# A change to a kernel

A Trainium2 kernel in raw Bass. Each change is traced through the code before it is run; then its result is given, and at the end why.

## The inputs

From the reference program:

~~~python
D_MODEL = 1024
BATCH = 1
SEQ = 1024
DEPTH = 1
ML_H = 4
ML_HD = D_MODEL // 8
ML_W = ML_H * ML_HD
ML_CONV = 4
ML_CHUNK = 64
ATT_H = 8
ATT_KV = 2
ATT_HD = 64
ATT_W = ATT_H * ATT_HD
WINDOW = 128
ATT_BLOCK = WINDOW
ROPE_THETA = 10000.0
MIX_W = ML_W + ATT_W
IN_COLS = 4 * ML_W + 2 * ML_H + ATT_W + 2 * ATT_KV * ATT_HD
D_FF = 2816
FFN_CONV = 3
N_MOD = 6
RMS_EPS = 1e-6
HEAD_DIM = 64
N_Q_HEADS = 8
N_KV_HEADS = 2
Q_PER_KV = N_Q_HEADS // N_KV_HEADS
ATTN_WIDTH = N_Q_HEADS * HEAD_DIM
KV_WIDTH = N_KV_HEADS * HEAD_DIM
ROPE_PAIRS = HEAD_DIM // 4
Q_BLOCK = 128
POOL_WINDOWS = (2, 4, 8, 16)
N_POOL_GROUPS = len(POOL_WINDOWS)
POOL_WIDTH = D_MODEL - ATTN_WIDTH
POOL_GROUP_DIM = POOL_WIDTH // N_POOL_GROUPS
MIX_WIDTH = ATTN_WIDTH + POOL_WIDTH
IN_WIDTH = ATTN_WIDTH + 2 * KV_WIDTH + POOL_WIDTH
D_FF_2 = ((8 * D_MODEL // 3 + 255) // 256) * 256
GRID_W = 64
EPS = 1e-6
_drawn_inputs = setup_inputs
def setup_inputs(seed=0):
    out = dict(first_inputs(seed))
    for name, value in second_inputs(seed + 1).items():
        if name != "x":
            out[name + "_2"] = value
    return out
def setup_inputs(seed=0):
    import zlib
    import numpy as np
    out = dict(_drawn_inputs(seed))
    spreads = {}
    factors = {'pre_mix_g': 3.751,
     'ml_conv_b': 8.0,
     'ml_i_b': 200.0,
     'ml_norm_g': 7.46,
     'attn_sinks': 8.0,
     'attn_norm_g': 4.042,
     'post_mix_g': 3.787,
     'pre_ffn_g': 2.773,
     'ffn_conv_b': 6.994,
     'post_ffn_g': 3.962,
     'norm1_g_2': 2.774,
     'q_norm_g_2': 8.0,
     'k_norm_g_2': 8.0,
     'pool_b_2': 6.442,
     'pool_scale_2': 3.127,
     'norm2_g_2': 7.709}
    for name, (base, spread) in spreads.items():
        noise = np.random.default_rng([zlib.crc32(name.encode()), seed]).standard_normal(out[name].shape)
        drawn = base * np.exp(spread * noise) if base else spread * noise
        out[name] = __import__('jax').numpy.asarray(drawn.astype(out[name].dtype))
    for name, factor in factors.items():
        out[name] = (out[name] * factor).astype(out[name].dtype)
    return out
~~~

## The kernel

This version passes the check below. Parts that the changes do not touch are left out, as marked.

~~~python
import math
from contextlib import ExitStack
import concourse.bass as bass
from concourse import mybir
F32 = mybir.dt.float32
F32R = mybir.dt.float32r
ALU = mybir.AluOpType
ACT = mybir.ActivationFunctionType
AX = mybir.AxisListType
P = 128
D = 1024
T = 1024
DK = D // P
NB = T // P
HALF = 512
FF = 2816
FT = FF // P
# ... lines 18 to 55 left out
    def half(self, mul=1, add=0):
        return At(self.off // 2, self.i, self.per // 2).val(mul, add)
# ... lines 58 to 69 left out
        self.eng, self.sem, self.n, self.box = eng, sem, start[0], start
# ... lines 71 to 74 left out
    def wait(self, back=0):
# ... lines 76 to 80 left out
def block_kernel(nc, a, out):
    ctx = ExitStack()
    with ctx:
# ... lines 84 to 86 left out
        def sem(name):
            if name not in sems:
                sems[name] = cleared.pop() if cleared else ctx.enter_context(nc.semaphore(name))
            return sems[name]
# ... lines 91 to 101 left out
        identF = sb("identF", [P, P])
# ... lines 103 to 146 left out
        ps = [ctx.enter_context(nc.psum_tensor(f"ps{i}", [P, T], F32)) for i in range(4)]
        up, down = ps[0:2], ps[2:4]
# ... lines 149 to 174 left out
        def split_hi_half(act, w, part, gate, n, done):
            cols_ = slice(part * HALF, (part + 1) * HALF)
# ... lines 177 to 183 left out
        def split_lo_half(dve, w, part, ready, n, done):
            cols_ = slice(part * HALF, (part + 1) * HALF)
# ... lines 186 to 238 left out
        def half(h):
            return slice(h * HALF, (h + 1) * HALF)
# ... lines 241 to 295 left out
        xt = ar(0, DK, T)
# ... lines 297 to 374 left out
            def pe(self, pe):
                if self.rounds == 2:
                    for k in range(DK):
                        pe.wait_ge(self.sq_done, k + 1)
                        sum_squares(self.sums[1], cbuf[:, k % 2, :], k == 0, k == DK - 1).then_inc(self.sum_done, 1)
# ... lines 380 to 418 left out
        with nc.Block("setup") as block:
# ... lines 420 to 472 left out
            def _(pe):
# ... lines 474 to 482 left out
                def turn(k):
                    if k >= 2:
                        pe.wait_ge(x_copied, k - 1)
                    for b in range(NB):
                        if k == 0 and b % 4 == 0:
                            pe.wait_ge(s_x[b // 4], 16)
                        mm = nc.tensor.transpose(down[k % 2][:, b * P:(b + 1) * P], xin[:, b, k * P:(k + 1) * P],
                                                 identF[:, :])
                    mm.then_inc(x_turned, 1)
# ... lines 492 to 734 left out
        LATE = len(late_row)
# ... lines 736 to 923 left out
        def in_dve(dve):
# ... lines 925 to 971 left out
            for t in range(N_IN):
# ... lines 973 to 997 left out
                for m in late_at(t):
# ... lines 999 to 1004 left out
                    add_ada_row(late_acc[seg % 2], late_row[m % LATE], k).then_inc(late_added, 1)
                for seg in late_closed(t - 2):
                    dve.wait_ge(late_reduced, seg + 1)
                    modulate(ADA_FIRST + seg, down[1][:, seg * DK:(seg + 1) * DK]).then_inc(late_done, 1)
# ... lines 1009 to 1015 left out
        def in_pool(pool):
# ... lines 1017 to 1022 left out
            def query(n):
                t = n + 2
                c, hi = cbuf[:, t % 4, :], query_hi_of[n % 2]
                pool.wait_ge(query_hi, n + 1)
                nc.gpsimd.tensor_tensor(c.bitcast(F32R), c, hi.bitcast(F32), ALU.subtract).then_inc(query_lo, 1)
# ... lines 1028 to 1076 left out
        c_turned, c_tokens, c_weights, c_values, c_gain = (
            sem("chunk_" + x) for x in ("turned", "tokens", "weights", "values", "gains"))
# ... lines 1079 to 1138 left out
        def chunk_act(act, keys):
            def tokens(c):
# ... lines 1141 to 1146 left out
                nc.scalar.activation(value_tok[c % 2][:, :, 0:P], ps_v, ACT.Copy).then_inc(c_tokens, 1)
# ... lines 1148 to 1171 left out
        def chunk_pe(pe, keys):
            def turn(c):
                if c:
                    pe.wait_ge(c_tokens, c)
                    pe.wait_ge(c_weights, c)
                for h in range(ML_H):
                    if c == 0:
                        pe.wait_ge(up_free, N_IN - 1 + h)
                    nc.tensor.transpose(ps_k[:, h, :], qk[:, 4 + h, tok(c)], identF[:, :])
                    nc.tensor.transpose(ps_v[:, h, :], vt[:, h, tok(c)], identF[:, :])
                    mm = nc.tensor.matmul(ps_s[:, h, :], qk[:, 4 + h, tok(c)], qk[:, h, tok(c)], start=True, stop=True)
                mm.then_inc(c_turned, 1)
# ... lines 1184 to 1312 left out
        def attention(name, full, stage, ka, va, mix=None, following=None):
# ... lines 1314 to 1345 left out
            class Keys:
                def act_key(self, act, g, r):
                    nc.scalar.activation(khh[64 * r:64 * r + 64, g, pad:kn], ka[64 * g:64 * g + 64, :],
                                         ACT.Copy).then_inc(S["keys"], 1)
# ... lines 1350 to 1352 left out
                def turned(self):
                    return down[0][:, :].rearrange("p (c g d) -> p c g d", g=2, d=64)
                def act_values(self, act):
                    act.wait_ge(S["vturned"], 1)
                    nc.scalar.activation(vall[:, pad // P:, :, 64:128], self.turned(), ACT.Copy).then_inc(S["vhi"], 1)
# ... lines 1358 to 1377 left out
                def pe(self, pe):
                    for c in range(NB):
                        mm = nc.tensor.transpose(down[0][:, c * P:(c + 1) * P], va[:, c * P:(c + 1) * P], identF[:, :])
                    mm.then_inc(S["vturned"], 1)
# ... lines 1382 to 1430 left out
            def side(gr):
# ... lines 1432 to 1434 left out
            with nc.Block(name) as block:
# ... lines 1436 to 1499 left out
                def _(act):
# ... lines 1501 to 1518 left out
                    def body(n, more):
                        for e in range(per_n):
# ... lines 1521 to 1529 left out
                            for h in range(2):
                                act.wait_ge(S["turned"], u.val(2, h + 1))
                                nc.scalar.activation(half_of(pths[(e // units) % 2], e, h), half_src(h),
                                                     ACT.Copy).then_inc(S["p_hi"], 1)
# ... lines 1534 to 1550 left out
                    def copy_out(gr):
                        act.wait_ge(S["pv"], gr.val(add=1))
                        ge(act, S["out"], gr)
                        nc.scalar.activation(otmp[0:64, :], ps_o[side(gr)][64:128, :], ACT.Copy).then_inc(S["out_copy"], 1)
# ... lines 1555 to 1560 left out
                def _(pe):
# ... lines 1562 to 1590 left out
                    def turn(n, e):
                        u, sl = unit(n, e), e % 2
                        pe.wait_ge(S["scaled"], u.val(add=1))
                        for h in range(2):
                            ge(pe, S["p_lo"], At(2 * u.off + h, u.i, 2 * u.per), -1)
                            for k in range(4):
                                src = prob[sl][:, (4 * h + k) * P:(4 * h + k + 1) * P] if full else \
                                    prob[sl][:, k * wk + h * P:k * wk + (h + 1) * P]
                                mm = nc.tensor.transpose(ps_t[:, (4 * h + k) * P:(4 * h + k + 1) * P], src,
                                                         identF[:, :])
                            mm.then_inc(S["turned"], 1)
                    def values(gr, g, last, keys=range(nkc)):
# ... lines 1603 to 1608 left out
                        for k in keys:
                            if full:
                                v = vall[:, k, g, :]
                                nc.tensor.matmul(o_, v, pths[g][:, k, :], start=(k == 0), stop=False,
                                                 skip_group_check=True)
# ... lines 1614 to 1636 left out
                    def body(n, more):
                        for e in range(per_n):
# ... lines 1639 to 1653 left out
                            if group_under(n, e) is not None:
                                if full:
                                    part = e % units
# ... lines 1657 to 1769 left out
            def pe(self, pe):
                in_pe(pe)
                self.last_turn = chunk_pe(pe, self.keys)
                pe.wait_ge(c_scaled, NB)
# ... lines 1774 to 1781 left out
        class Mix:
# ... lines 1783 to 1801 left out
            def pool_add(self, pool, pair, h=0):
                total = self.square_of(h, 2 * pair)
                pool.wait_ge(self.squared, 4 * h + 2 * pair + 2)
                nc.gpsimd.tensor_tensor(total, total, self.square_of(h, 2 * pair + 1), ALU.add).then_inc(self.added, 1)
# ... lines 1806 to 1808 left out
            def pe_sum(self, pe, h):
                for pair in range(2):
                    pe.wait_ge(self.added, 2 * h + pair + 1)
# ... lines 1812 to 1847 left out
            def act(self, act):
                def hi(h, j):
                    act.wait_ge(self.product, 4 * h + j - 3)
                    nc.scalar.activation(hhi[:, j, half(h)], qa[:, j - 4, half(h)], ACT.Copy).then_inc(self.op_hi, 1)
                nc.scalar.activation(hhi[:, 3, :], self.tile(3), ACT.Copy).then_inc(self.op_hi, 1)
# ... lines 1853 to 1886 left out
        class OutProjection:
# ... lines 1888 to 1892 left out
            def sp(self, sp):
                sp.wait_ge(self.lead.op_lo, self.lead.lows)
                sp.dma_start(xt, x_park).then_inc(self.back, 16)
                for t in range(4, DK + 4):
                    load(sp, At(self.base + t), tile_source(At(self.base + t)))
            def pe(self, pe):
                norm, base = self.norm, self.base
                self.lead.pe_pair(pe, base, self.u0)
                for t in (2, 3):
                    pe.wait_ge(up_free, self.u0 + t + 1)
                    product(pe, up[t % 2], At(base + t))
                for i in range(4):
                    if i < 2:
                        pe.wait_ge(up_free, self.u0 + 4 + i + 1)
                    pe.wait_ge(lo_done, base + 4 + i + 1 + RAW)
                    product_half(quad[i], base + 4 + i, 0).then_inc(self.first_half, 1)
                product_half(quad[0], base + 4, 1, range(0, 4))
                norm.pe_sums(pe, 0, 0)
                product_half(quad[0], base + 4, 1, range(4, DK)).then_inc(used, 1)
                for i in (1, 2):
                    product_half(quad[i], base + 4 + i, 1).then_inc(used, 1)
                product_half(quad[3], base + 7, 1, range(0, 5))
                if norm.rounds == 2:
                    norm.pe_sums(pe, 1, 0)
                product_half(quad[3], base + 7, 1, range(5, DK)).then_inc(used, 1)
# ... lines 1918 to 1995 left out
        def feed_forward(name, base, y, conv_gelu, lead, norm, tail=None, next_w=None, finish=None):
# ... lines 1997 to 2000 left out
            if tail:
                B = {x: sem(f"{name}_tail_{x}") for x in ("sum", "added", "early_hi", "early_lo")}
            else:
                B = {x: sem(f"{name}_tail_{x}") for x in ("sum", "added")}
# ... lines 2005 to 2018 left out
            def tail_add(dve, n):
                fo, tok = n % DK, half(n // DK)
                dve.wait_ge(B["sum"], n + 1)
                nc.vector.tensor_tensor(y[:, fo, tok], y[:, fo, tok], tail_bank(n), ALU.add).then_inc(B["added"], 1)
# ... lines 2023 to 2070 left out
            def pe_program(pe):
# ... lines 2072 to 2084 left out
                def last_products():
# ... lines 2086 to 2088 left out
                    for n in range(2 * DK):
# ... lines 2090 to 2092 left out
                        else:
                            pe.wait_ge(B["added"], n - 3)
# ... lines 2095 to 2101 left out
                        if n == DK + 1:
                            pe.wait_ge(up_free, u0 + 4 * groups)
                            pe.wait_ge(B["added"], DK)
                        if DK + 1 <= n < DK + 5:
                            finish.pe(pe, n - DK - 1)
                    pe.wait_ge(B["added"], 2 * DK)
                    for b in range(NB // 2, NB):
                        finish.pe(pe, b)
                def tail_products():
                    rows = tail_rows()
                    def part(n, r, ending):
# ... lines 2113 to 2121 left out
                    def bank_free(n):
# ... lines 2123 to 2126 left out
                        elif n < DK + 4:
                            pe.wait_ge(B["added"], n - 7)
                        else:
                            pe.wait_ge(B["added"], n - 3)
# ... lines 2131 to 2145 left out
                    for n in range(DK, 2 * DK):
# ... lines 2147 to 2152 left out
                        else:
                            part(n, 3, False).then_inc(used, 4)
# ... lines 2155 to 2181 left out
            def act_program(act):
# ... lines 2183 to 2202 left out
                def pair_hi(g, k):
                    p = pair_no(g, k // 2)
                    act.wait_ge(F["prod"], p.val(add=1))
                    nc.scalar.activation(hidhi[:, p.off % 4, :], cb(p, 1), ACT.Copy).then_inc(F["phi"], 1)
# ... lines 2207 to 2226 left out
                def tail_operands():
                    nc.scalar.preload_act_table_set(LN_EXP)
                    act.wait_ge(F["plo"], FT)
                    def squares(h, k):
                        act.wait_ge(B["added"], h * DK + k + 1)
# ... lines 2232 to 2266 left out
            def dve_program(dve):
# ... lines 2268 to 2301 left out
                def add_down(g, rows, fos=range(DK)):
                    for fo in fos:
                        if fo == DK - 1:
                            dve.wait_ge(used, rows[1].val(add=1 + RING))
# ... lines 2306 to 2320 left out
                def middle(g):
                    rows = [tile_no(g, 4), tile_no(g, 5)]
# ... lines 2323 to 2342 left out
                def tail_operands():
                    g, rows = At(groups - 1), tail_rows()
# ... lines 2345 to 2353 left out
                    def add(n):
                        if n == 2 * DK - 1:
                            dve.wait_ge(used, next_w + RING)
                            nc.vector.tensor_tensor(y[:, DK - 1, half(1)], y[:, DK - 1, half(1)], tail_bank(n), ALU.add)\
                              .then_inc(B["added"], 1)
# ... lines 2359 to 2414 left out
        norm1_2 = HalfNorm("norm1_2", xt, lambda k: par_col("norm1_g_2", k), None, 0, y=y_ff, y_gain=lambda k: coef_col(3, k),
                           x_in=x_back, x_back=x_back2,
# ... lines 2417 to 2500 left out
        tables, squared, summed, logs, roots, normed, turned, stepped, q_hi, q_lo, passed = (
# ... lines 2502 to 2506 left out
        class SecondInput:
# ... lines 2508 to 2539 left out
            def rotate(self, pe, n):
# ... lines 2541 to 2546 left out
                mm.then_inc(turned, 1)
            def pe(self, pe):
                ffn1.pe(pe)
                norm1_2.pe_quad(pe, T_IN2, ffn1.early)
                for t in range(4, N_IN2):
                    pe.wait_ge(up_free, in2_base + t + 1)
                    w, acc = At(t + T_IN2), up[t % 2]
                    if t < 6:
                        product(pe, acc, w)
                        if t == 4:
                            self.head_sums(pe, 0)
                        else:
                            self.rotate(pe, 0)
                    else:
                        n = t - 5
                        between = {2: lambda n=n: self.head_sums(pe, n), 6: lambda n=n: self.rotate(pe, n)}
                        if t == 9:
                            between[7] = lambda: self.keys.pe(pe)
                        product_by_tiles(pe, acc, w, between, passed if t == 9 else None)
                pe.wait_ge(up_free, in2_base + 8 + 3)
# ... lines 2567 to 2581 left out
            def query_hi(self, act, j):
# ... lines 2583 to 2586 left out
                nc.scalar.activation(self.hi_part(j).bitcast(F32R), self.row_of(5 + j), ACT.Copy).then_inc(q_hi, 1)
            def act(self, act):
                ffn1.act(act)
                act.wait_ge(norm1_2.parked, 32)
                for t in range(N_IN2):
# ... lines 2592 to 2607 left out
                    if t in POOLED2:
# ... lines 2609 to 2615 left out
                        nc.scalar.activation(pool_u[:, g, :], acc, ACT.Copy).then_inc(up_free, 1)
                        act.wait_ge(up_free, in2_base + t + 3)
                        act.sem_inc(pooling.given, 1)
                    else:
                        nc.scalar.activation(self.row_of(t), acc, ACT.Copy).then_inc(up_free, 1)
# ... lines 2621 to 2634 left out
            def head_norm(self, dve, n):
                row = self.row_of(ROPED2[n])
# ... lines 2637 to 2639 left out
            def rope(self, dve, n):
                row = self.row_of(ROPED2[n])
                if n == 0:
                    dve.wait_ge(tables, 32)
                dve.wait_ge(turned, n + 1)
                nc.vector.tensor_tensor(turned_sin2, turned_sin2, sin_t, ALU.mult).then_inc(stepped, 1)
                nc.vector.tensor_tensor(row, row, cos_t, ALU.mult).then_inc(stepped, 1)
                dve.wait_ge(stepped, 3 * n + 2)
                nc.vector.tensor_tensor(row, row, turned_sin2, ALU.add).then_inc(stepped, 1)
            def query_lo(self, dve, j):
                row = self.row_of(5 + j)
                dve.wait_ge(q_hi, j + 1)
                nc.vector.tensor_tensor(row.bitcast(F32R), row, self.hi_part(j), ALU.subtract).then_inc(q_lo, 1)
# ... lines 2653 to 2694 left out
        class Operands:
# ... lines 2696 to 2700 left out
            def hi(self, act, j):
# ... lines 2702 to 2705 left out
                nc.scalar.activation(hhi[:, j, :], self.tile(j), ACT.Copy).then_inc(self.op_hi, 1)
# ... lines 2707 to 2747 left out
        class SecondNorm(HalfNorm):
            def park(self, sp):
                for h in range(2):
# ... lines 2751 to 2755 left out
                    sp.dma_start(x_park[:, :, half(h)], xt[:, :, half(h)]).then_inc(self.parked, 16)
# ... lines 2757 to 2836 left out
        class SplitFeedForward:
            PAIRS = FT
            Q = FT // 2
# ... lines 2840 to 2844 left out
            UNITS = 7 * Q
            def __init__(self, name, base, y, lead, norm, gate_w, val_w, v0, down_w, finish):
                self.base, self.y, self.lead, self.norm, self.finish = base, y, lead, norm, finish
                self.gate_w, self.val_w, self.v0, self.down_w = gate_w, val_w, v0, down_w
                self.F = {x: sem(f"{name}_{x}") for x in (
                    "raw0", "raw1", "wsum", "whi", "wlo", "tsum", "thi", "tlo", "mm", "gate", "first", "copied", "summed", "hsum",
                    "stored", "dload", "dsum", "dstored", "unit0", "unit1", "unit2", "unit3", "hi", "lo", "mm2",
                    "taken", "added", "xadd", "x_in")}
                self.early = None
                over_hi, over_lo = (v[:, :].rearrange("p (k t) -> p k t", t=T) for v in (chunk_work, lead_work))
                self.th, self.tl, self.x_in = sum_hi, sum_lo, over_hi
# ... lines 2856 to 2859 left out
                self.even, self.odd = (v.rearrange("p (a c) -> p a c", a=2)
# ... lines 2861 to 2867 left out
            def wh(self, e):
                return whi[:, (self.base + e // 2) % RING, half(e % 2)]
            def wl(self, e):
                return wlo[:, (self.base + e // 2) % RING, half(e % 2)]
# ... lines 2872 to 2877 left out
            def bank(self, j, z):
                b = (up, down)[j % 2]
# ... lines 2880 to 2884 left out
            def copied(self, eng, n, what):
                eng.wait_ge(self.F["copied"], 4 * n + {"c1": 1, "c7": 2, "c11": 3, "g2": 4}[what])
# ... lines 2887 to 2890 left out
            def added(self, eng, i, n):
                eng.wait_ge(self.F["added"], 4 * (i - 1) + n + 1)
# ... lines 2893 to 2897 left out
                return range(at, at + 1 + extra.get(j, 0))
            def down_slot(self, u):
                return u % 7
            def m_slot(self, u):
                at, h = ((4, 1), (0, 1), (0, 0), (4, 0))[u % 8 // 2]
                k = at + 2 * (u % 2)
                return self.tl[:, k, half(h)], self.tl[:, k + 1, half(h)]
# ... lines 2905 to 2911 stand in the diff
                else:
                    eng.wait_ge(self.F["mm2"], self.multiplied2(u - 8))
            def w_free(self, eng, u):
                if u < 7:
                    eng.wait_ge(self.F["mm"], 7 * (self.PAIRS - 3) + u + 1)
                else:
                    eng.wait_ge(self.F["mm2"], self.multiplied2(u - 7))
            def ends_at(self, u):
                i, q = divmod(u - 7, self.Q)
                return i if q == self.Q - 1 else None
            def row(self, n, h):
                return self.y[:, n, half(h)]
            def out_bank(self, side, n):
                return side[n // 2][:, half(n % 2)]
            def load_pair(self, sp, j):
                s = self.F["raw" + str(j % 2)]
                for t, (w, v0) in enumerate(((self.gate_w, 0), (self.val_w, self.v0))):
                    dst = self.tile_of(j, t).rearrange("p (k c) -> p k c", k=DK)
                    sp.dma_start(dst, columns(w, At(j), v0)).then_inc(s, 16)
            def store_hidden(self, sp, q):
# ... lines 2932 to 2937 left out
                for i, v in ((0, he[:, 1, :]), (1, ho[:, 1, :]), (2, ho[:, 0, :])):
                    sp.dma_start(hid_blocks[i, q], v).then_inc(F["stored"], 16)
                sp.wait_ge(F["hsum"], 4 * q + 4)
                for i, v in ((3, self.tb[0]), (4, self.tb[1]), (5, self.tb[2]), (6, he[:, 0, :])):
                    sp.dma_start(hid_blocks[i, q], v).then_inc(F["stored"], 16)
            def load_down_rows(self, sp, s):
# ... lines 2944 to 2948 left out
                for r, dst in ((2 * q, self.even), (2 * q + 1, self.odd)):
                    src = self.down_w[0][r * P:(r + 1) * P, :].rearrange("p (a c) -> p a c", a=2)[:, :, c0:c0 + 256]
                    sp.dma_start(dst, src).then_inc(self.F["dload"], 16)
            def store_down_sums(self, sp, s):
                q, c0 = s // 2, 256 * (s % 2)
                sp.wait_ge(self.F["dsum"], 4 * s + 4)
                for i, v in ((0, self.even), (2, self.odd)):
                    dst = down_sums[i:i + 2, q, :, c0:c0 + 256].rearrange("a p c -> p a c")
                    sp.dma_start(dst, v).then_inc(self.F["dstored"], 16)
            def load_unit(self, sp, u):
                F, (i, q) = self.F, divmod(u, self.Q)
                kind, at, block = self.DOWN[i]
                if u >= 4:
                    sp.wait_ge(F["lo"], 2 * (u - 4) + 2)
# ... lines 2963 to 2969 left out
            def sp(self, sp):
# ... lines 2971 to 2990 left out
                sp.wait_ge(F["dstored"], 32 * 2 * self.Q)
                sp.wait_ge(F["stored"], 112 * (self.Q - 1))
                for u in range(self.UNITS):
                    if u == 7:
                        self.store_hidden(sp, self.Q - 1)
                    if u == self.Q - 1:
                        sp.wait_ge(F["stored"], 112 * self.Q)
                    self.load_unit(sp, u)
                    if u == self.Q - 1:
                        sp.wait_ge(F["mm"], 7 * (self.PAIRS - 2))
                        sp.dma_start(self.x_in, x_park).then_inc(F["x_in"], 16)
                self.finish.sp(sp)
            def pe_pair(self, pe, j):
                F, n = self.F, j - 2
                for e in range(7):
                    z = (0, 1, 2, 0, 1, 2, 3)[e]
                    pe.wait_ge(F["wlo"], 7 * n + e + 1)
                    if e == 0:
                        if n < 2:
                            pe.wait_ge(F["gate"], n + 1)
                        else:
                            self.copied(pe, n - 2, "c11")
                    elif e == 1 and n >= 2:
                        self.summed(pe, n - 2, "u4")
                    elif e == 2:
# ... lines 3016 to 3019 left out
                    elif e == 3:
                        self.copied(pe, n, "c1")
                    elif e == 4:
                        self.summed(pe, n, "u2")
                    elif e == 5:
                        self.copied(pe, n, "c7")
                    elif e == 6 and n >= 2:
                        self.summed(pe, n - 2, "c12")
                    o, hi, lo = self.bank(j, z), self.wh(e), self.wl(e)
                    fresh = e in (0, 1, 2, 6)
                    for k in range(4):
                        if n == 0 and e in self.T_OF:
                            pe.wait_ge(F["tlo"], self.T_SPLITS.index((self.T_OF[e], k)) + 1)
                        ws = slice(k * P, (k + 1) * P)
                        mhi, mlo = self.operand(e, k)
                        nc.tensor.matmul(o, hi[:, ws], mhi, start=fresh and k == 0, stop=False, skip_group_check=True)
                        nc.tensor.matmul(o, hi[:, ws], mlo, start=False, stop=False, skip_group_check=True)
                        mm = nc.tensor.matmul(o, lo[:, ws], mhi, start=False, stop=(k == 3), skip_group_check=True)
                    mm.then_inc(F["mm"], 1)
            def pe_unit(self, pe, u):
                F, (i, q) = self.F, divmod(u, self.Q)
                side = down if i in (1, 2, 4, 6) else up
                pe.wait_ge(F["lo"], 2 * u + 2)
# ... lines 3043 to 3050 stand in the diff
                        if i == 2:
# ... lines 3052 to 3070 stand in the diff
                        self.added(pe, 5, 3)
# ... lines 3072 to 3080 stand in the diff
                    multiplied(act, At(self.base + e // 2))
                else:
                    act.wait_ge(F["mm"], 7 * (n - 1) + e + 1)
                if e in self.SUM_AT:
                    act.wait_ge(F["wsum"], 4 * n + self.SUM_AT[e])
                else:
                    act.wait_ge(F["raw" + str(j % 2)], 32 * (n // 2 + 1))
                nc.scalar.activation(self.wh(e), self.weight(j, e), ACT.Copy).then_inc(F["whi"], 1)
            def act_sum(self, act, i, k):
                at, h = self.T_AT[i]
                act.wait_ge(self.F["tsum"], 4 * k + 4)
                nc.scalar.activation(self.th[:, at + k, half(h)], kept[:, at + k, half(h)], ACT.Copy).then_inc(self.F["thi"], 1)
# ... lines 3093 to 3096 left out
            def act_second_gate(self, act, j):
# ... lines 3098 to 3100 left out
                nc.scalar.activation(g, g, ACT.Silu).then_inc(F["copied"], 1)
            def act_unit(self, act, u):
# ... lines 3103 to 3105 left out
                nc.scalar.activation(self.wh(self.down_slot(u)), self.sums[s], ACT.Copy).then_inc(F["hi"], 1)
                self.m_free(act, u)
                nc.scalar.activation(self.m_slot(u)[0], shared[:, s * HALF:(s + 1) * HALF], ACT.Copy).then_inc(F["hi"], 1)
            def act_ended(self, act, i):
                if i != 1:
                    return
                for n in range(4):
                    act.wait_ge(self.F["mm2"], self.ended(1, n))
                    nc.scalar.activation(self.row(n, 0), self.out_bank(down, n), ACT.Copy).then_inc(self.F["taken"], 1)
            def act(self, act):
# ... lines 3116 to 3130 left out
                for j in range(2, self.PAIRS):
                    n = j - 2
                    def ahead(e):
                        if j < last:
                            self.act_weight(act, j + 1, e)
                        elif e:
# ... lines 3137 to 3145 left out
                    nc.scalar.activation(self.gate_of(j)[:, half(1)], self.bank(j, 0), ACT.Copy).then_inc(F["copied"], 1)
# ... lines 3147 to 3149 left out
                    nc.scalar.activation(self.val_of(j)[:, half(1)], self.bank(j, 2), ACT.Copy).then_inc(F["copied"], 1)
                    ahead(2)
                    act.wait_ge(F["mm"], 7 * n + 4)
                    nc.scalar.activation(self.gate_of(j)[:, half(0)], self.bank(j, 0), ACT.Silu).then_inc(F["copied"], 1)
# ... lines 3154 to 3156 left out
                for u in range(7, self.UNITS):
                    self.act_ended(act, self.ends_at(u))
                    self.act_unit(act, u)
                self.finish.act(act)
            def dve_weight(self, dve, j, e):
                F, n = self.F, j - 2
                dve.wait_ge(F["whi"], 7 * n + e + 1)
                nc.vector.tensor_tensor(self.wl(e), self.weight(j, e), self.wh(e).bitcast(F32), ALU.subtract).then_inc(F["wlo"], 1)
# ... lines 3165 to 3174 left out
            def dve_product(self, dve, j, h):
                F, n = self.F, j - 2
                if h == 0:
                    self.copied(dve, n, "c11")
                    self.summed(dve, n, "c21")
                    if j % 2 == 0:
                        dve.wait_ge(F["stored"], 112 * (j // 2))
                else:
                    self.copied(dve, n, "g2")
# ... lines 3184 to 3192 left out
            def dve_unit(self, dve, u):
                F, s = self.F, u % 4
                dve.wait_ge(F["hi"], 2 * u + 1)
                e = self.down_slot(u)
                nc.vector.tensor_tensor(self.wl(e), self.sums[s], self.wh(e).bitcast(F32), ALU.subtract).then_inc(F["lo"], 1)
                dve.wait_ge(F["hi"], 2 * u + 2)
                mhi, mlo = self.m_slot(u)
                nc.vector.tensor_tensor(mlo, shared[:, s * HALF:(s + 1) * HALF], mhi.bitcast(F32), ALU.subtract)\
                  .then_inc(F["lo"], 1)
            def dve_ended(self, dve, i):
                F = self.F
                if i is None or i == 0:
                    return
# ... lines 3206 to 3229 stand in the diff
                for i, k in self.T_SPLITS[0:12]:
                    self.dve_sum(dve, i, k)
                for e in range(4):
                    self.dve_weight(dve, 2, e)
                for i, k in self.T_SPLITS[12:]:
                    self.dve_sum(dve, i, k)
# ... lines 3236 to 3239 left out
                for j in range(2, self.PAIRS):
                    n = j - 2
                    g, v = self.gate_of(j), self.val_of(j)
                    def ahead(e):
                        if j < last:
                            self.dve_weight(dve, j + 1, e)
                        elif e:
# ... lines 3247 to 3252 left out
                    self.copied(dve, n, "c1")
# ... lines 3254 to 3262 left out
                    self.copied(dve, n, "c7")
# ... lines 3264 to 3266 left out
                    nc.vector.tensor_tensor(v[:, half(0)], v[:, half(0)], self.bank(j, 2), ALU.add).then_inc(F["summed"], 1)
                    self.dve_product(dve, j, 0)
                    ahead(5)
                    ahead(6)
                self.dve_last_block(dve, last)
                self.dve_product(dve, last, 1)
# ... lines 3273 to 3279 stand in the diff
                pool.wait_ge(self.F[name], n)
            def pool_weights(self, pool, j):
                F, n = self.F, j - 2
                pool.wait_ge(F["raw" + str(j % 2)], 32 * (n // 2 + 1))
                if n:
                    pool.wait_ge(F["wlo"], 7 * n)
# ... lines 3286 to 3300 left out
            def pool_hidden(self, pool, q):
# ... lines 3302 to 3304 left out
                else:
                    self.summed(pool, 2 * q - 1, "product1")
                    pool.wait_ge(F["stored"], 112 * q)
# ... lines 3308 to 3312 left out
            def pool_down(self, pool, s):
                F, e, o = self.F, self.even, self.odd
# ... lines 3315 to 3320 left out
            def pool(self, pool):
# ... lines 3322 to 3333 left out
                self.pool_hidden(pool, self.Q - 1)
                pool.wait_ge(F["x_in"], 16)
                for at, h, ready in ((4, 1, 1), (0, 0, 4), (4, 0, 4)):
                    for n in range(4):
                        self.added(pool, ready, n)
                        r = self.row(at + n, h)
                        nc.gpsimd.tensor_tensor(r, r, self.x_in[:, at + n, half(h)], ALU.add).then_inc(F["xadd"], 1)
        x_again = sem("x_again")
        norm2_2 = SecondNorm("norm2_2", xt, lambda k: par_col("norm2_g_2", k), None, 4, keep=kept)
        operands2 = Operands()
        out2 = OutSecond("w_out_2", T_OUT2, operands2, norm2_2, x_again)
        out2.first_added = sem("w_out_2_first_added")
# ... lines 3346 to 3378 stand in the diff
        "attn_sinks", "attn_norm_g", "w_out", "post_mix_g", "pre_ffn_g", "w_up", "ffn_conv_w", "ffn_conv_b",
        "w_down", "post_ffn_g", "norm1_g_2", "w_in_2", "q_norm_g_2", "k_norm_g_2", "pool_w_2", "pool_b_2",
        "pool_scale_2", "w_out_2", "norm2_g_2", "w_gate_2", "w_up_2", "w_down_2"]
def position_tables():
    import numpy as _np
    f = _np.float32
    t = _np.arange(T)
# ... lines 3386 to 3389 left out
    row = ((t // 64).astype(f)[None, :] * inv[:, None]).astype(f)
    col = ((t % 64).astype(f)[None, :] * inv[:, None]).astype(f)
    two = _np.tile(_np.concatenate([row, row, col, col]), (2, 1))
    rope = _np.stack([_np.cos(one), _np.sin(one), _np.cos(two), _np.sin(two)], axis=1).astype(f)
    edge = _np.zeros((4, 2, 8), f)
    for g, w in enumerate((2, 4, 8, 16)):
# ... lines 3396 to 3413 left out
~~~

## The check

Each version is built for the chip and then run in the instruction-level simulator with its race detector on. The run must end, and the outputs must be finite and agree with the reference within bounds. A version can fail by a data race, a semaphore race, a deadlock, NaN or inf, wrong values, a read of memory that it has not written, or a refusal by the build. The simulator fills memory that was never written with NaN and refuses most reads of bytes that still belong to an earlier tile.

## Change 1, to the kernel above

~~~diff
--- before.py
+++ after.py
@@ -2905,7 +2905,7 @@
             def multiplied2(self, u, n=3):
                 return u + 3 * (u // self.Q) + (n + 1 if u % self.Q == self.Q - 1 else 1)
             def ended(self, i, n):
-                return self.multiplied2(self.Q * i + self.Q - 1, n)
+                return self.multiplied2(self.Q * i + self.Q - 1, n) - (1 if i == 6 else 0)
             def m_free(self, eng, u):
                 if u < 8:
                     eng.wait_ge(self.F["mm"], 7 * (self.PAIRS - 3) + (2, 3, 5, 6)[u // 2])
@@ -3043,8 +3043,6 @@
                 if q == 0 and i < 2:
                     self.copied(pe, self.PAIRS - 4 + i, "c11")
                     self.summed(pe, self.PAIRS - 4 + i, "c12")
-                hi, lo = self.wh(self.down_slot(u)), self.wl(self.down_slot(u))
-                mhi, mlo = self.m_slot(u)
                 fresh = q == 0 and i in (0, 1, 4, 5)
                 for n in range(4):
                     if q == 0 and i >= 2:
@@ -3052,19 +3050,29 @@
                             pe.wait_ge(F["taken"], n + 1)
                         else:
                             self.added(pe, i - 2, n)
-                    ws, o = slice(n * P, (n + 1) * P), self.out_bank(side, n)
-                    nc.tensor.matmul(o, hi[:, ws], mhi, start=fresh, stop=False, skip_group_check=True)
-                    nc.tensor.matmul(o, hi[:, ws], mlo, start=False, stop=False, skip_group_check=True)
-                    mm = nc.tensor.matmul(o, lo[:, ws], mhi, start=False, stop=(q == self.Q - 1), skip_group_check=True)
+                    mm = self.unit_row(u, n, side, fresh)
                     if n == 3 or q == self.Q - 1:
                         mm.then_inc(F["mm2"], 1)
+            def unit_row(self, u, n, side, fresh=False):
+                hi, lo = self.wh(self.down_slot(u)), self.wl(self.down_slot(u))
+                mhi, mlo = self.m_slot(u)
+                ws, o = slice(n * P, (n + 1) * P), self.out_bank(side, n)
+                nc.tensor.matmul(o, hi[:, ws], mhi, start=fresh, stop=False, skip_group_check=True)
+                nc.tensor.matmul(o, hi[:, ws], mlo, start=False, stop=False, skip_group_check=True)
+                return nc.tensor.matmul(o, lo[:, ws], mhi, start=False, stop=(u % self.Q == self.Q - 1), skip_group_check=True)
+            def pe_last_units(self, pe):
+                F, a, b = self.F, self.UNITS - 2, self.UNITS - 1
+                pe.wait_ge(F["lo"], 2 * b + 2)
+                for n in range(4):
+                    self.unit_row(a, n, down)
+                    self.unit_row(b, n, down).then_inc(F["mm2"], 1)
             def pe(self, pe):
                 F = self.F
                 self.lead.pe(pe)
                 self.norm.pe_quad(pe, self.base)
                 for j in range(2, self.PAIRS):
                     self.pe_pair(pe, j)
-                for u in range(self.UNITS):
+                for u in range(self.UNITS - 2):
                     self.pe_unit(pe, u)
                     b = u - 6 * self.Q - 4
                     if b == 0:
@@ -3072,9 +3080,12 @@
                         pe.wait_ge(F["xadd"], 12)
                     if 0 <= b < NB // 2:
                         self.finish.pe(pe, b)
-                self.added(pe, 6, 3)
-                for b in range(NB // 2, NB):
-                    self.finish.pe(pe, b)
+                    elif b == NB // 2:
+                        self.finish.pe_left(pe)
+                self.pe_last_units(pe)
+                for n in range(4):
+                    self.added(pe, 6, n)
+                    self.finish.pe_right(pe, n)
             def act_weight(self, act, j, e):
                 F, n = self.F, j - 2
                 if n == 0:
@@ -3206,24 +3217,27 @@
                 if i == 2:
                     dve.wait_ge(F["x_in"], 16)
                 for n in range(4):
-                    dve.wait_ge(F["mm2"], self.ended(i, n))
-                    up_n, down_n = self.out_bank(up, n), self.out_bank(down, n)
-                    if i == 1:
-                        dve.wait_ge(F["taken"], n + 1)
-                        nc.vector.tensor_tensor(self.row(4 + n, 1), self.row(n, 0), up_n, ALU.add).then_inc(F["added"], 1)
-                    elif i == 2:
-                        nc.vector.tensor_tensor(self.row(n, 1), self.x_in[:, n, half(1)], down_n, ALU.add).then_inc(F["added"], 1)
-                    elif i == 3:
-                        nc.vector.tensor_tensor(self.row(n, 0), self.row(n, 0), up_n, ALU.add).then_inc(F["added"], 1)
-                    elif i == 4:
-                        self.added(dve, 3, n)
-                        nc.vector.tensor_tensor(self.row(4 + n, 0), self.row(n, 0), down_n, ALU.add).then_inc(F["added"], 1)
-                    elif i == 5:
-                        dve.wait_ge(F["xadd"], 4 + n + 1)
-                        nc.vector.tensor_tensor(self.row(n, 0), self.row(n, 0), up_n, ALU.add).then_inc(F["added"], 1)
-                    else:
-                        dve.wait_ge(F["xadd"], n + 1)
-                        nc.vector.tensor_tensor(self.row(4 + n, 1), self.row(4 + n, 1), down_n, ALU.add).then_inc(F["added"], 1)
+                    self.dve_ended_row(dve, i, n)
+            def dve_ended_row(self, dve, i, n):
+                F = self.F
+                dve.wait_ge(F["mm2"], self.ended(i, n))
+                up_n, down_n = self.out_bank(up, n), self.out_bank(down, n)
+                if i == 1:
+                    dve.wait_ge(F["taken"], n + 1)
+                    nc.vector.tensor_tensor(self.row(4 + n, 1), self.row(n, 0), up_n, ALU.add).then_inc(F["added"], 1)
+                elif i == 2:
+                    nc.vector.tensor_tensor(self.row(n, 1), self.x_in[:, n, half(1)], down_n, ALU.add).then_inc(F["added"], 1)
+                elif i == 3:
+                    nc.vector.tensor_tensor(self.row(n, 0), self.row(n, 0), up_n, ALU.add).then_inc(F["added"], 1)
+                elif i == 4:
+                    self.added(dve, 3, n)
+                    nc.vector.tensor_tensor(self.row(4 + n, 0), self.row(n, 0), down_n, ALU.add).then_inc(F["added"], 1)
+                elif i == 5:
+                    dve.wait_ge(F["xadd"], 4 + n + 1)
+                    nc.vector.tensor_tensor(self.row(n, 0), self.row(n, 0), up_n, ALU.add).then_inc(F["added"], 1)
+                else:
+                    dve.wait_ge(F["xadd"], n + 1)
+                    nc.vector.tensor_tensor(self.row(4 + n, 1), self.row(4 + n, 1), down_n, ALU.add).then_inc(F["added"], 1)
             def dve(self, dve):
                 F, last = self.F, self.PAIRS - 1
                 self.lead.dve(dve)
@@ -3273,7 +3287,8 @@
                 for u in range(7, self.UNITS):
                     self.dve_ended(dve, self.ends_at(u))
                     self.dve_unit(dve, u)
-                self.dve_ended(dve, 6)
+                for n in range(3):
+                    self.dve_ended_row(dve, 6, n)
                 self.finish.dve(dve)
             def pool_link(self, pool, name, n, ins):
                 ins.then_inc(self.F[name], 1)
@@ -3346,33 +3361,73 @@
         rows = chunk_work[:, :].rearrange("p (b d) -> p b d", d=D)
         out_v = out[0].rearrange("(b p) d -> b p d", p=P)
         class Output:
+            LATE = range(NB // 2, NB)
             def __init__(self):
                 self.turned, self.copied, self.stored = sem("out_turned"), sem("out_copied"), sem("out_stored")
-                self.other = sem("out_other_half")
+                self.left, self.right = sem("out_left_turned"), sem("out_right_turned")
+                self.left_copied, self.act_right, self.dve_right = sem("out_left_copied"), sem("out_act_right"), sem("out_dve_right")
+            def late_bank(self, b):
+                return up[b % 2][:, half(b // 2 % 2)]
+            def last_bank(self, odd):
+                return down[0][:, half(odd)][:, 0:256].rearrange("p (a c) -> p a c", a=2)
+            def last_rows(self, odd):
+                return rows[:, NB // 2 + odd:NB:2, 896:1024]
+            def turn(self, o, k, b):
+                return nc.tensor.transpose(o, xt[:, k, b * P:(b + 1) * P], identF[:, :])
             def pe(self, pe, b):
                 if b >= 2:
                     pe.wait_ge(self.copied, b - 1)
-                if b >= NB // 2 + 2:
-                    pe.wait_ge(self.other, b - NB // 2 - 1)
                 for k in range(DK):
-                    mm = nc.tensor.transpose(up[b % 2][:, k * P:(k + 1) * P], xt[:, k, b * P:(b + 1) * P], identF[:, :])
+                    mm = self.turn(up[b % 2][:, k * P:(k + 1) * P], k, b)
                 mm.then_inc(self.turned, 1)
+            def pe_left(self, pe):
+                for b in self.LATE:
+                    pe.wait_ge(self.copied, 3 if b % 2 == 0 else 4)
+                    for k in range(4):
+                        mm = self.turn(self.late_bank(b)[:, k * P:(k + 1) * P], k, b)
+                    mm.then_inc(self.left, 1)
+            def pe_right(self, pe, n):
+                for i, b in enumerate(self.LATE):
+                    if n == 0:
+                        pe.wait_ge(self.left_copied, i + 1)
+                    if n < 3:
+                        mm = self.turn(self.late_bank(b)[:, n * P:(n + 1) * P], 4 + n, b)
+                    else:
+                        mm = self.turn(self.last_bank(b % 2)[:, i // 2, :], 7, b)
+                    if n >= 2:
+                        mm.then_inc(self.right, 1)
             def act(self, act):
-                for b in range(NB):
-                    wide = slice(0, T) if b < NB // 2 else half(0)
+                for b in range(NB // 2):
                     act.wait_ge(self.turned, b + 1)
-                    nc.scalar.activation(rows[:, b, wide], up[b % 2][:, wide], ACT.Copy).then_inc(self.copied, 1)
+                    nc.scalar.activation(rows[:, b, :], up[b % 2][:, :], ACT.Copy).then_inc(self.copied, 1)
+                for i, b in enumerate(self.LATE):
+                    act.wait_ge(self.left, i + 1)
+                    nc.scalar.activation(rows[:, b, half(0)], self.late_bank(b), ACT.Copy).then_inc(self.left_copied, 1)
+                for i, b in enumerate(self.LATE):
+                    if i % 2 == 0:
+                        act.wait_ge(self.right, i + 1)
+                        nc.scalar.activation(rows[:, b, 512:896], self.late_bank(b)[:, 0:384], ACT.Copy).then_inc(self.act_right, 1)
+                act.wait_ge(self.right, 4 + 3)
+                nc.scalar.activation(self.last_rows(0), self.last_bank(0), ACT.Copy).then_inc(self.act_right, 1)
             def dve(self, dve):
-                for b in range(NB // 2, NB):
-                    dve.wait_ge(self.turned, b + 1)
-                    nc.vector.tensor_copy(rows[:, b, half(1)], up[b % 2][:, half(1)]).then_inc(self.other, 1)
+                for i, b in enumerate(self.LATE):
+                    if i % 2:
+                        dve.wait_ge(self.right, i + 1)
+                        nc.vector.tensor_copy(rows[:, b, 512:896], self.late_bank(b)[:, 0:384]).then_inc(self.dve_right, 1)
+                ffn2.dve_ended_row(dve, 6, 3)
+                dve.wait_ge(self.right, 4 + 4)
+                nc.vector.tensor_copy(self.last_rows(1), self.last_bank(1)).then_inc(self.dve_right, 1)
             def sp(self, sp):
-                for b in range(NB):
+                for b in range(NB // 2):
                     sp.wait_ge(self.copied, b + 1)
-                    if b >= NB // 2:
-                        sp.wait_ge(self.other, b - NB // 2 + 1)
                     sp.dma_start(out_v[b], rows[:, b, :]).then_inc(self.stored, 16)
-                sp.wait_ge(self.stored, 16 * NB)
+                for i, b in enumerate(self.LATE):
+                    sp.wait_ge(self.left_copied, i + 1)
+                    sp.dma_start(out_v[b][:, half(0)], rows[:, b, half(0)]).then_inc(self.stored, 16)
+                for i, b in enumerate(self.LATE):
+                    sp.wait_ge(self.dve_right if i % 2 else self.act_right, 3)
+                    sp.dma_start(out_v[b][:, half(1)], rows[:, b, half(1)]).then_inc(self.stored, 16)
+                sp.wait_ge(self.stored, 16 * (NB + NB // 2))
         ffn2 = SplitFeedForward("ffn2", T_FF2, xt, out2, norm2_2, a["w_gate_2"], a["w_up_2"], 0, a["w_down_2"], Output())
         attention("attn2", True, SecondInput, ka, va, mix=operands2, following=ffn2)
 _INS = ["x", "c", "w_ada", "b_ada", "pre_mix_g", "w_in", "ml_conv_w", "ml_conv_b", "ml_i_b", "ml_f_b", "ml_norm_g",
~~~

### Trace

1. The diff, hunk by hunk.
 - `ended`: subtracts 1 for i == 6; semaphore mm2.
 - `pe_unit`: the operands and three matmuls move to `unit_row`; `pe_last_units` interleaves units 75 and 76 by row, on the `down` banks.
 - `pe`: the loop stops at UNITS - 2, `pe_left` is called at b == 4, then the last units, then `pe_right(n)` behind `added(6, n)`.
 - `dve_ended`: its row body becomes `dve_ended_row`.
 - `dve`: only rows 0 to 2 of i = 6 run before `finish.dve`.
 - `Output`: token blocks 4 to 7 are turned in pieces through one bank each of `up`, and through 256 columns of the two banks of `down[0]`. New semaphores are left, right, left_copied, act_right, dve_right; `other` goes. Stores of blocks 4 to 7 split into halves.

2. mm2 counts. FT = 22, so Q = 11 and UNITS = 77. `multiplied2(74)` = 74 + 18 + 1 = 93, which is the count after unit 74. `pe_last_units` increments only on unit 76's rows, giving 94, 95, 96, 97. `ended(6, n)` = 76 + 18 + n + 1 - 1 = 94 + n. These agree. Is any other wait past 93? `m_free` reaches unit 68 and `w_free` unit 69, both below. `ends_at(76)` looks at unit 69 (q = 3) and returns None, so no loop call reaches i = 6. The counts hold.

3. Interleaved units. Does row n of unit 75 have its operands? The wait is `lo >= 2 * 76 + 2` = 154, the last of 77 pairs of `lo` increments, so unit 75's are in too. Slots: units 75 and 76 use weight slots 75 % 7 = 5 and 6, and m slots 75 % 8 = 3 and 4; distinct, and no later unit overwrites them. `fresh` is False by default, as in the old rule for i = 6. Stop is set only where u % 11 == 10, hence on 76. Per bank the sum is the same products in the same order, 75 then 76. The row increment sits on unit 76's last matmul; the Trainium skill's TensorE page says matmuls complete in program order, so 94 + n means row n is whole. Row n lies in its own `down` bank, so DVE reading row n meets PE writing only row n + 1.

4. `pe_left`, reached at u = 74, where b = 74 - 66 - 4 = 4. Question: are the sources final? Blocks 4 to 7 are token half 1, and k 0 to 3 is `row(n, 1)`. It is written at i = 2 from x_in and `down`, and no later branch nor the pool list ((4,1), (0,0), (4,0)) touches it. PE passed `self.added(pe, 5, 3)` at b == 0, count 20, well after i = 2's count 8 on the same DVE order. Final.
 Destinations: `late_bank` gives b = 4 up[0] half 0, 5 up[1] half 0, 6 up[0] half 1, 7 up[1] half 1. Block 2 last used up[0], freed by copied 3; block 3 used up[1], freed by copied 4. The waits are 3 for even and 4 for odd. The i = 5 sums in `up` were drained before b == 0. Closed.

5. `pe_right`. At n = 0 it waits left_copied i + 1 before overwriting that block's bank, so ACT's read of it is complete; ACT may still be reading a later block, which is another bank. For n = 0 to 2 columns 0 to 383 receive k = 4, 5, 6, each behind added(6, n) = 21, 22, 23. `right` rises to 1..4 at n = 2 and 5..8 at n = 3. The n = 2 increment for block b also covers n = 0 and 1, by the same in-order completion.
 At n = 3 the target is down[0] halves 0 and 1, the banks of rows 0 and 1. Is DVE still reading them? The wait for added 24 follows DVE's reads of all four rows. Closed.

6. Bank conflicts among the readers. ACT reads blocks 4 and 6 (up[0] halves 0 and 1) at right 1 and 3; DVE reads 5 and 7 (up[1] halves) at right 2 and 4. PE at that time works on a later block, or on `down[0]`. For the last column ACT waits right 7: 5, 6, 7 are blocks 4, 5, 6, so both even turns are done, while PE may still write block 7 into down[0] half 1, a different bank from ACT's half 0. DVE waits 8. DVE's row 3 reads down[1] half 1, which nothing else uses. No shared bank.

7. Deadlock. DVE runs rows 0 to 2, then waits right 2 and 4. PE reaches those from added 23 and left_copied 4. ACT supplies left_copied before it waits on `right`. Then DVE does row 3, added 24, PE runs n = 3, right reaches 8, and both readers finish. Earlier, PE at b = 2 needs copied 1, so ACT must be past `act_unit(76)`; that needs only units up to 69 and loads paced by `lo`. DVE's `dve_ended(5)` at u = 72 needs unit 65 and PE's u = 70 wait needs its result; PE does not hold anything back before that. `pe_last_units` needs lo 154, which DVE gives without units 75 and 76. No cycle.

8. SBUF rows. `rows` and `x_in` both view chunk_work. The last x_in reads are the pool's, with xadd 12 waited by PE at b == 0 before any turn, and DVE's i = 2 reads are earlier still. ACT and DVE writes follow PE through `turned`, `left` or `right`. Column cover for a late block: 0:512, 512:896, 896:1024, complete and disjoint. `last_rows(1)` takes 5:8:2, blocks 5 and 7, shape [128, 2, 128], matching the PSUM view; even is 4 and 6. The left store reads 0:512 while only columns from 512 are written. The operands are a Copy and a `tensor_copy` from PSUM to fp32 SBUF, legal on ACT and DVE.

9. SP. The right-half store waits for 3 on act_right (two blocks plus the last column) or on dve_right (likewise three). `stored` takes 4 + 4 + 4 transfers = 192 = 16 * (8 + 4), waited only as a total. Each new semaphore has one incrementing engine. Four more semaphores net come through `sem`; the total in use stands in left-out lines, so it is not decided here.

10. `Output.dve` names `ffn2`, bound in the enclosing function before `attention` emits programs. `row(4 + n, 1)` for DVE still waits xadd n + 1 inside `dve_ended_row`.

11. Weighing. No count, bank or byte range disagrees. The riskiest access is the n = 3 turn into down[0], an accumulator bank, closed by `self.added(pe, 6, n)` at 24. Leftover doubt lies in the stepped slice of `rows` and the semaphore total. The forecast is a pass.

Verdict before the run: it passes the check (chance of passing: 88 in 100).

### Result

The version passed the check.

## Why change 1 passed

A near version failed with a data race:

~~~text
PsumBankConflict: PSUM bank conflict (core 0): PE WRITE(ps0) and the earlier Activation READ(ps0) both use PSUM bank 0, partitions 0-31, and nothing orders them: the earlier instruction is Activation instruction #1370 and engine PE is only synchronized with Activation instructions through #1369.
Prior Instruction I-8664 : ACT Activation wait:S[mix_logs]>=1 out=[dt.float32@chunk_work_set+4608:[[8192, 128], [1, 384]]] in=[dt.float32@ps0_set:[[1024, 128], [1, 384]], 0, 1, 0] func=ActivationFunctionType.Copy  update:S[mix_squares_added]++1
[cut]
~~~

From that version to this one (the hunks that bear on the fault; one other is left out):

~~~diff
--- before.py
+++ after.py
@@ -3369,4 +3369,8 @@
             def late_bank(self, b):
                 return up[b % 2][:, half(b // 2 % 2)]
+            def last_bank(self, odd):
+                return down[0][:, half(odd)][:, 0:256].rearrange("p (a c) -> p a c", a=2)
+            def last_rows(self, odd):
+                return rows[:, NB // 2 + odd:NB:2, 896:1024]
             def turn(self, o, k, b):
                 return nc.tensor.transpose(o, xt[:, k, b * P:(b + 1) * P], identF[:, :])
@@ -3387,5 +3391,8 @@
                     if n == 0:
                         pe.wait_ge(self.left_copied, i + 1)
-                    mm = self.turn(self.late_bank(b)[:, n * P:(n + 1) * P], 4 + n, b)
+                    if n < 3:
+                        mm = self.turn(self.late_bank(b)[:, n * P:(n + 1) * P], 4 + n, b)
+                    else:
+                        mm = self.turn(self.last_bank(b % 2)[:, i // 2, :], 7, b)
                     if n >= 2:
                         mm.then_inc(self.right, 1)
@@ -3397,20 +3404,18 @@
                     act.wait_ge(self.left, i + 1)
                     nc.scalar.activation(rows[:, b, half(0)], self.late_bank(b), ACT.Copy).then_inc(self.left_copied, 1)
-                for part in range(2):
-                    for i, b in enumerate(self.LATE):
-                        if i % 2 == 0:
-                            act.wait_ge(self.right, 4 * part + i + 1)
-                            cols_ = slice(384, 512) if part else slice(0, 384)
-                            nc.scalar.activation(rows[:, b, half(1)][:, cols_], self.late_bank(b)[:, cols_], ACT.Copy)\
-                              .then_inc(self.act_right, 1)
+                for i, b in enumerate(self.LATE):
+                    if i % 2 == 0:
+                        act.wait_ge(self.right, i + 1)
+                        nc.scalar.activation(rows[:, b, 512:896], self.late_bank(b)[:, 0:384], ACT.Copy).then_inc(self.act_right, 1)
+                act.wait_ge(self.right, 4 + 3)
+                nc.scalar.activation(self.last_rows(0), self.last_bank(0), ACT.Copy).then_inc(self.act_right, 1)
             def dve(self, dve):
-                for part in range(2):
-                    if part:
-                        ffn2.dve_ended_row(dve, 6, 3)
-                    for i, b in enumerate(self.LATE):
-                        if i % 2:
-                            dve.wait_ge(self.right, 4 * part + i + 1)
-                            cols_ = slice(384, 512) if part else slice(0, 384)
-                            nc.vector.tensor_copy(rows[:, b, half(1)][:, cols_], self.late_bank(b)[:, cols_]).then_inc(self.dve_right, 1)
+                for i, b in enumerate(self.LATE):
+                    if i % 2:
+                        dve.wait_ge(self.right, i + 1)
+                        nc.vector.tensor_copy(rows[:, b, 512:896], self.late_bank(b)[:, 0:384]).then_inc(self.dve_right, 1)
+                ffn2.dve_ended_row(dve, 6, 3)
+                dve.wait_ge(self.right, 4 + 4)
+                nc.vector.tensor_copy(self.last_rows(1), self.last_bank(1)).then_inc(self.dve_right, 1)
             def sp(self, sp):
                 for b in range(NB // 2):
~~~

The easiest break is PE's fourth pass, `pe_right` at n = 3, which runs while ACT may still be copying `self.late_bank(b)[:, 0:384]`. PE waits only `self.added(pe, 6, n)`, count 24. DVE supplies that after its own copies of blocks 5 and 7, so it orders the odd blocks. Nothing there waits on `act_right`, so ACT's copies of blocks 4 and 6 stay unordered.

The near version sent n = 3 to columns 384:512 of `late_bank(b)`. The columns differ but the bank is the same. Its message pairs a PE write of ps0 with Activation #1370, a 384-column read in bank 0: block 4, since `up[0]` is ps0. PE is synchronized only through #1369, likely the last `left_copied` copy.

Here `self.turn(self.last_bank(b % 2)[:, i // 2, :], 7, b)` writes `down[0]` instead. Its two banks held rows 0 and 1 of i = 6, last read by DVE before count 24. ACT reads `last_bank(0)` only at right 7, after PE's turns of blocks 4 and 6; DVE reads `last_bank(1)` at 8.

The deciding rule is by bank, not column: the message and the Trainium skill's PSUM page agree, and that page says disjoint columns of a bank still collide.

On a chip. No chip run of this version is shown, and a pass in the simulator leaves that open.

The trace in hindsight. The forecast was right. Steps 5 and 6 decided it: the n = 3 target is `down[0]`, released by count 24, and PE is "on a later block, or on `down[0]`" while ACT reads the banks of blocks 4 and 6. They did not spell out that count 24 leaves ACT's copies unordered.

Step 3 is false in "meets PE writing only row n + 1": `pe_last_units` waits nothing between rows, so PE may be on any later row, up to 3. Each row still has its own bank.

Step 9 left the semaphore total to unprinted lines; the pass settles it, and the stepped slice of `rows` from step 11.

To carry over. When a late transpose is packed into a PSUM bank whose earlier columns another engine is still copying out, check by bank that the writer's wait covers every reading engine; here a DVE count said nothing about ACT's reads.
